# A change to a kernel

A Trainium2 kernel in raw Bass. Each change is traced through the code before it is run; then its result is given, and at the end why.

## The inputs

From the reference program:

~~~python
D_MODEL = 1024
BATCH = 1
SEQ = 512
DEPTH = 2
HEAD_DIM = 64
BLOCK = 128
DIFF_HEADS = 6
DIFF_QK_DIM = HEAD_DIM // 2
DIFF_V_DIM = HEAD_DIM
DIFF_WIDTH = DIFF_HEADS * DIFF_V_DIM
GMLP_GROUPS = 4
GMLP_GROUP_DIM = 64
GMLP_WIDTH = GMLP_GROUPS * GMLP_GROUP_DIM
CHUNK = 128
SWA_HEADS = 6
SWA_KV_HEADS = 2
SWA_GROUP = SWA_HEADS // SWA_KV_HEADS
SWA_WIDTH = SWA_HEADS * HEAD_DIM
WINDOW = 128
MIX_WIDTH = DIFF_WIDTH + GMLP_WIDTH + SWA_WIDTH
IN_SIZES = (DIFF_HEADS * 2 * DIFF_QK_DIM, DIFF_HEADS * 2 * DIFF_QK_DIM, DIFF_WIDTH,
            GMLP_WIDTH, GMLP_WIDTH,
            SWA_WIDTH, SWA_KV_HEADS * HEAD_DIM, SWA_KV_HEADS * HEAD_DIM)
IN_WIDTH = 384 + 384 + 384 + 256 + 256 + 384 + 128 + 128
D_FF = ((-(-8 * D_MODEL // 3) + 255) // 256) * 256
PLE_DIM = 256
N_ATTN_HEADS = DIFF_HEADS + SWA_HEADS
ALIBI_MAX_EXP = 8.0
EPS = 1e-6
NEG_INF = -1e30
RET_HEADS = 4
RET_DK = 128
RET_DV = 128
RET_CHUNK = 128
RET_THETA = 10000.0
DIL_HEADS = 8
DIL_DH = 64
def setup_inputs(seed=0):
    out = dict(first_inputs(seed))
    for name, value in second_inputs(seed + 1).items():
        if name != "x":
            out[name + "_2"] = value
    return out
def setup_inputs(seed=0):
    import zlib
    import numpy as np
    out = dict(_drawn_inputs(seed))
    spreads = {}
    factors = {'lam_q2': 6.723,
     'gmlp_ln_b': 4.587,
     'swa_sinks': 5.18,
     'g_ple_gate': 3.877,
     'ffn_pre_norm_2': 4.539,
     'gla_b_a_2': 5.654,
     'ffn_post_norm_2': 4.741}
    for name, (base, spread) in spreads.items():
        noise = np.random.default_rng([zlib.crc32(name.encode()), seed]).standard_normal(out[name].shape)
        drawn = base * np.exp(spread * noise) if base else spread * noise
        out[name] = __import__('jax').numpy.asarray(drawn.astype(out[name].dtype))
    for name, factor in factors.items():
        out[name] = (out[name] * factor).astype(out[name].dtype)
    return out
~~~

## The kernel

This version passes the check below. Parts that the changes do not touch are left out, as marked.

~~~python
import math
from contextlib import ExitStack
import numpy as np
import concourse.bass as bass
from concourse import mybir
F32 = mybir.dt.float32
F32R = mybir.dt.float32r
I32 = mybir.dt.int32
ACT = mybir.ActivationFunctionType
ALU = mybir.AluOpType
AX = mybir.AxisListType
P = 128
D = 1024
S = 512
KT = D // P
TB = S // P
# ... lines 17 to 20 left out
RING = 4
UNIT = 8 * P
DIFF_H, SWA_H, DIL_H, RET_H, GLA_H = 6, 6, 8, 4, 4
GLA_CHUNK = 64
GLA_DV = 256
AQ, AK, AV, BU, BV, CQ, CK, CV = 0, 3, 6, 9, 11, 13, 16, 17
# ... lines 27 to 32 left out
OUT, MISC = 5, 7
# ... lines 34 to 59 left out
        self.n, self.u0, self.e0, self.m0, self.moving = n, u0, e0, m0, moving
def plan():
    u, e, m, out = 0, len(LIN), 0, {}
    for name, n, banks, moving in linears():
# ... lines 64 to 67 left out
    at, n = {}, 0
# ... lines 69 to 75 left out
        at[name] = n
# ... lines 77 to 82 left out
def program(nc, x_in, p_in, weights, cols_in, gmlp_in, dist_in, ident_in, rotary_in,
            ret_dil_in, gla_in, wa2_in, y_out):
    lin, UNITS = plan()
    col_at, NCOL = column_layout()
    with ExitStack() as ctx:
        def sb(name, shape, dt=F32):
            return ctx.enter_context(nc.sbuf_tensor(name, shape, dt))
        def sem(name):
            return ctx.enter_context(nc.semaphore(name))
        x = sb("x", [P, KT, S])
        mvh = sb("mvh", [P, KT, S], F32R)
        mvl = sb("mvl", [P, KT, S], F32R)
        big = sb("big", [P, 28, S])
# ... lines 96 to 99 left out
        tab = sb("tab", [P, 2560])
        scr = sb("scr", [P, 10, S])
        cols = sb("cols", [P, NCOL])
        ident = sb("ident", [P, P])
# ... lines 104 to 107 left out
        g1, u1, s1 = scr[:, 0:2, :], scr[:, 2:4, :], scr[:, 4:6, :]
# ... lines 109 to 115 stand in the diff
            return scr[:, 3:10:3, :] if e else scr[:, 0:3, :]
        def diff_squares(t):
            return scr[:, 6, :] if t < 2 else big[:, 21, :]
        def window_cat(part, b):
            return part[:, 5:8, b * P:(b + 1) * P]
        diff_out = [big[:, 18 + t, :] for t in range(3)]
# ... lines 122 to 124 left out
        neg_max, row_sum = small[:, 48:64], small[:, 64:80]
        inv = small[:, 80:96]
        lam_s = small[:, 96:104]
# ... lines 128 to 130 left out
        osum, orstd, o_v, o_t = (small[:, 320 + 8 * i:328 + 8 * i] for i in range(4))
        norm_stats = diag[:, 0, 0:96]
        neg_sinks = small[:, 144:144 + SWA_H]
        sink_c = small[:, 160:168]
        decay = small[:, 168:200]
        var4, rstd4, neg_half = small[:, 128:132], small[:, 132:136], small[:, 136:137]
        diff_max, diff_sum = small[:, 256:264], small[:, 352:400]
        rec2, ratio = small[:, 300:304], small[:, 304:308]
        gvar = small[:, 308:312]
        ret_vars = small[:, 232:248]
        banks = [ctx.enter_context(nc.psum_tensor(f"bank{i}", [P, 512], F32)) for i in range(8)]
# ... lines 142 to 146 left out
        w_hi_ready, w_lo_ready, lo_by_dve = sem("w_hi_ready"), sem("w_lo_ready"), sem("lo_by_dve")
        unit_done, half_done = sem("unit_done"), sem("half_done")
        mv_free, mixed_free, mix_in_free = sem("mv_free"), sem("mixed_free"), sem("mix_in_free")
        out_done, last_out = sem("out_done"), sem("last_out")
        bank_free = sem("bank_free")
        mv_hi, mv_lo = sem("mv_hi"), sem("mv_lo")
# ... lines 153 to 163 left out
        vt_done, vt_copied = sem("vt_done"), sem("vt_copied")
        dil_scores, dil_scaled, dil_exp = sem("dil_scores"), sem("dil_scaled"), sem("dil_exp")
# ... lines 166 to 185 stand in the diff
        ret_var, ret_rstd, ret_shift = sem("ret_var"), sem("ret_rstd"), sem("ret_shift")
# ... lines 187 to 194 left out
        def ge(eng, s, v):
            if not isinstance(v, int) or v > 0:
                eng.wait_ge(s, v)
        def unit_loop(eng, n, body, tail=0):
# ... lines 199 to 215 left out
        def col(name, k=0, n=1):
            return cols[:, col_at[name] + k:col_at[name] + k + n]
# ... lines 218 to 229 left out
        class Group:
            def __init__(self, n):
# ... lines 232 to 239 left out
                self.banks = SCORE if self.diff else SCORE[0:2]
        DIFF_GROUPS = SWA_GROUPS = TB * 3
        GROUPS = [Group(n) for n in range(DIFF_GROUPS + SWA_GROUPS)]
# ... lines 243 to 250 stand in the diff
            last = 8 * (s - 8) - 1
            UNIT_SLOT[s] = max(n for n in range(SLOTS) if FIRST[n] <= last and sum(WORK[n]))
            UNIT_EARLY[s] = last < FIRST[UNIT_SLOT[s]] + WORK[UNIT_SLOT[s]][0]
        PLACE = {m: s for s, m in enumerate(A_TILES)}
        VT_SLOT = {3: 3, 4: 4, 13: 5}
# ... lines 256 to 271 stand in the diff
            return TB * l + b
        def pair(p):
            return GROUPS[p // 2], p % 2
# ... lines 275 to 283 left out
        def home_free(eng, l, p):
            g, e = pair(p)
            if g.diff and g.t:
# ... lines 287 to 294 stand in the diff
            if g.diff:
# ... lines 296 to 300 left out
        def sum_of(g, c):
            at = sum_at(g, c)
            return (diff_sum if g.diff else row_sum)[:, at:at + 1]
# ... lines 304 to 331 left out
        VT = {"a0": ([AV, AV + 1, AV + 2, BV, BV + 1, CV], 0), "a1": ([AV, AV + 1, AV + 2, BV, BV + 1, CV], 6),
# ... lines 333 to 342 left out
        DIRECT = {"final": KT - 1}
# ... lines 344 to 407 left out
        block = ctx.enter_context(nc.Block())
# ... lines 409 to 432 left out
        def _(pool):
# ... lines 434 to 458 left out
            chain = Chain(pool, pool_chain)
            def sub_norm(l, t):
# ... lines 461 to 488 stand in the diff
                    if UNIT_SLOT[s] == n:
                        splits(L.u0 + s + RING + 1)
                if n == 6:
# ... lines 492 to 508 stand in the diff
                i, m = s - 4, B_TILES[s]
                pool.wait_ge(bank_free, lin["b_mix_in0"].e0 + s + 1)
                nc.gpsimd.tensor_tensor(big[:, m, :], big[:, m, :], swapped[:, i % 2, :], ALU.add).then_inc(rotated, 1)
# ... lines 512 to 579 left out
            for l in range(LAYERS):
                a, out = lin[f"a_in{l}"], lin[f"a_out{l}"]
                if l == 0:
# ... lines 583 to 586 left out
                    splits(4)
                    add_squares("a_in0", 4, KT)
                    root("a_in0")
                splits(a.u0 + 9 + RING)
                for n in range(max(UNIT_SLOT.values()) + 1):
                    attention_slot(l, n)
                for k in range(SPLIT_FROM):
                    splits(out.u0 + RING + k + 1)
                    add_squares(f"a_out{l}", k, min(k + 1, SPLIT_FROM - 1))
# ... lines 596 to 633 left out
        def _(act):
# ... lines 635 to 713 left out
                def moved(k):
                    act.wait_ge(x_ready, XIN[name] + k + 1)
                    nc.scalar.activation(mvh[:, k, :], x[:, k, :], ACT.Copy, scale=col(f"b_post{l}", k)).then_inc(mv_hi, 1)
# ... lines 717 to 738 left out
            def ffn_out(name, in_name, tail=0):
# ... lines 740 to 748 left out
                if name[0] == "a":
                    l = int(name[-1])
                    act.wait_ge(p_loaded, 16 * (l + 1))
                    nc.scalar.activation(mvh[:, 4:6, :], y[:, 0:2, :], ACT.Copy).then_inc(p_hi, 1)
# ... lines 753 to 755 left out
                unit_loop(act, FT - 4, body)
# ... lines 757 to 769 stand in the diff
                def exps(p):
# ... lines 771 to 773 left out
                    nc.scalar.activation(e, e, ACT.Exp, scale=-1.0, bias=neg_max[:, at:at + 1],
                                         accum_out=row_sum[:, at:at + 1]).then_inc(dil_exp, 1)
                def copy_pt(p):
                    w = (dil_pair(p)[0] + 1) * P
                    act.wait_ge(dil_pt, p + 1)
                    if p >= 2:
                        act.wait_ge(dil_pv, p - 1)
                    nc.scalar.activation(ptile[:, p % 2, 0:w], banks[(0, 6)[p % 2]][:, 0:w],
                                         ACT.Copy).then_inc(dil_pt_copied, 1)
# ... lines 783 to 814 left out
            def ret_high(h):
                act.wait_ge(gated_ready, 2 * LAYERS + h + 1)
                nc.scalar.activation(mvh[:, h, :], ret_gated[:, h % 2, :], ACT.Copy).then_inc(mv_hi, 1)
            def attention_slot(l, n):
# ... lines 819 to 834 stand in the diff
                    home_free(act, l, p)
# ... lines 836 to 859 stand in the diff
                        exps(g, 0)
                        turned_value()
                        copy_pt(2 * n - 2)
# ... lines 863 to 890 stand in the diff
                        after_unit(L, 0, s)
            def transposed_value(key, i, bank=None):
                tiles, n0 = VT[key]
                act.wait_ge(vt_done, n0 + i + 1)
                nc.scalar.activation(big[:, tiles[i], :], (bank or banks[6 + i % 2])[:, :],
                                     ACT.Copy).then_inc(vt_copied, 1)
# ... lines 897 to 958 left out
            for l in range(LAYERS):
# ... lines 960 to 964 left out
                for s in range(9):
                    after_unit(L, 0, s)
                    if s == 5:
                        act.wait_ge(lam_sum, l + 1)
                        nc.scalar.activation(lam_s[:, 2:4], lam_s[:, 0:2], ACT.Exp).then_inc(lam_exp, 1)
                for i in range(3):
# ... lines 971 to 977 stand in the diff
# ... lines 978 to 980 left out
                    else:
                        act.wait_ge(unit_done, L.u0 + k + 1)
                    src = banks[BACK_A[i]][:, part(half)]
                    square(f"a_out{l}", i, src)
                    nc.scalar.activation(y[:, k, part(half)], src, ACT.Copy,
                                         scale=col(f"a_post{l}", k)).then_inc(y_scaled, 1)
# ... lines 987 to 1058 left out
        def _(dve):
# ... lines 1060 to 1185 left out
            def ffn_out(name, last_up):
# ... lines 1187 to 1201 left out
                with dve.Fori(0, (FT - 6) // RING) as t:
                    for j in range(RING):
# ... lines 1204 to 1210 stand in the diff
                src, i = banks[LIN[s % 4 if s < B_DENSE else s % 2]], s - 4
                dve.wait_ge(unit_done, L.u0 + s + 1)
                if not 0 <= i < 16:
                    nc.vector.tensor_tensor(big[:, m, :], src[:, :], rstd_b[:, :], ALU.mult).then_inc(bank_free, 1)
                    return
                cos, sin, step = (2, 3, 32) if i < 8 else (0, 1, 64)
# ... lines 1217 to 1302 left out
            def retention_tail():
# ... lines 1304 to 1306 left out
                ret_centre(3)
# ... lines 1308 to 1328 stand in the diff
                    if g.diff:
                        at = c
                        ge(dve, a_exp, ITEMS * l + g.item0 - 4 + c + 1 if g.n else 0)
                        bias, slope, first = diff_dist[:, 384 - g.qb * P:896 - g.qb * P], diff_slopes[h], 3e38
                    else:
                        p = 2 * g.n + c
                        at = p % 4
                        done = g.item0 + c - 3 if p >= DIFF_PAIRS + 4 else 4 * DIFF_GROUPS
# ... lines 1337 to 1356 stand in the diff
                            evacuate(l, s)
                if n == 0:
                    dve.wait_ge(tables, 16 * (2 * l + 2))
                if n < len(GROUPS):
                    g = GROUPS[n]
                    dve.wait_ge(a_scores, len(GROUPS) * l + n + 1)
                    for c in range(g.items):
# ... lines 1364 to 1370 stand in the diff
                    nc.vector.tensor_copy(diff_out[t], banks[OUT][:, :]).then_inc(o_taken, 1)
# ... lines 1372 to 1394 stand in the diff
                    dve.wait_ge(mv_hi, moved(l, f"d{m}") + 1)
                    nc.vector.scalar_tensor_tensor(out=mvl[:, m, :], in0=diff_out[m], scalar=col(f"g_sub{l}"),
                                                   in1=mvh[:, m, :].bitcast(F32), op0=ALU.mult,
                                                   op1=ALU.subtract).then_inc(mv_lo, 1)
# ... lines 1399 to 1411 left out
                if n in MIX:
# ... lines 1413 to 1432 stand in the diff
                prod = onorm[:, 0, 0:64].rearrange("p (a c) -> p a c", c=32)
                chain(nc.vector.tensor_tensor(prod, v[:, :, 0, :], v[:, :, 1, :], ALU.mult))
                nc.vector.reduce_sum(lam_s[:, 0:2], prod, AX.X).then_inc(lam_sum, 1)
# ... lines 1436 to 1463 left out
            def gmlp_low(l, g):
                dve.wait_ge(mv_hi, moved(l, f"g{g}") + 1)
                nc.vector.tensor_tensor(mvl[:, 3 + g, :], gtmp[:, g, :], mvh[:, 3 + g, :].bitcast(F32),
                                        ALU.subtract).then_inc(mv_lo, 1)
# ... lines 1468 to 1585 left out
            for l in range(LAYERS):
# ... lines 1587 to 1589 left out
                for s in range(9):
                    if s == 5:
                        lam(l)
# ... lines 1593 to 1599 stand in the diff
                mixed = post(f"a_mix{l}")
# ... lines 1601 to 1701 left out
        def _(pe):
# ... lines 1703 to 1943 left out
            def transpose_value(key, i, bank=None):
                tiles, n0 = VT[key]
                ge(pe, vt_copied, n0 + i - 1)
                for b in range(TB):
                    last = nc.tensor.transpose((bank or banks[6 + i % 2])[:, b * P:(b + 1) * P],
                                               big[:, tiles[i], b * P:(b + 1) * P], ident[:, :])
                last.then_inc(vt_done, 1)
# ... lines 1951 to 1985 left out
                def products(half):
                    if n >= len(B_WORK):
                        return
                    n0 = B_FIRST[n] + (B_WORK[n][0] if half else 0)
                    for i in range(n0, n0 + B_WORK[n][half]):
                        s, k = B_DENSE + i // 8, i % 8
                        if k == 0:
                            pe.wait_ge(w_lo_ready, L.u0 + s + 1)
                            pe.wait_ge(bank_free, L.e0 + s - 1)
                        last = three(banks[LIN[s % 2]], (L.u0 + s) % RING, k, k, k == 0, k == 7)
                        if k == 7:
                            last.then_inc(unit_done, 1)
# ... lines 1998 to 2091 left out
            def attention_slot(l, n):
# ... lines 2093 to 2108 left out
                    last.then_inc(a_scores, 1)
# ... lines 2110 to 2121 stand in the diff
                        else:
                            pt_ready(pe, l, p - 1 if p == DIFF_PAIRS else p - 2)
# ... lines 2124 to 2126 left out
                    last.then_inc(a_pt, 1)
                def products(half):
                    n0 = FIRST[n] + (WORK[n][0] if half else 0)
# ... lines 2130 to 2136 stand in the diff
                            pe.wait_ge(bank_free, L.e0 + s - 1)
# ... lines 2138 to 2143 stand in the diff
                    pe.wait_ge(bank_free, L.e0 + AV + 3)
                    transpose_value(f"a{l}", 2, banks[4])
# ... lines 2146 to 2153 stand in the diff
                        pe.wait_ge(a_scaled, ITEMS * l + 4 * DIFF_GROUPS)
# ... lines 2155 to 2172 stand in the diff
                    products(1)
                    if n in DIFF_SPREAD:
# ... lines 2175 to 2199 stand in the diff
                    for e in range(2):
                        last = nc.tensor.matmul(banks[OUT][64 * e:64 * e + 64, :], tok(AV + t, kb, 64 * e, 64),
                                                diff_probs(e)[:, kb, :], start=(kb == 0), stop=(kb == TB - 1))
                last.then_inc(a_pv, 1)
            def diff_turn(l, t):
                pe.wait_ge(osq_ready, 3 * l + t + 1)
                if t == 2:
                    pe.wait_ge(mix_taken, 2 * l + 2)
                for b in range(TB):
                    last = nc.tensor.transpose(diff_bank(t)[:, b * P:(b + 1) * P],
                                               diff_squares(t)[:, b * P:(b + 1) * P], ident[:, :])
                last.then_inc(osq_turned, 1)
            def diff_spread(l, t):
                pe.wait_ge(orstd_wide, 3 * l + t + 1)
                for b in range(TB):
                    last = nc.tensor.transpose(diff_bank(t)[:, b * P:(b + 1) * P],
                                               diff_squares(t)[:, b * P:(b + 1) * P], ident[:, :])
                last.then_inc(orstd_spread, 1)
            def weigh_window(l, qb):
                p = DIFF_PAIRS + 6 * qb + 4
                pt_ready(pe, l, p)
# ... lines 2221 to 2230 stand in the diff
                        last = nc.tensor.matmul(banks[OUT][64 * e:64 * e + 64, 0:3 * P], tok(CV, kb0 + i, 64 * e, 64),
# ... lines 2232 to 2269 stand in the diff
                        pe.wait_ge(w_lo_ready, out.u0 + i + 1)
# ... lines 2271 to 2478 left out
    at, n = column_layout()
# ... lines 2480 to 2508 left out
    diff = -np.abs(p - (np.arange(896)[None] - 384)).astype(np.float32)
# ... lines 2510 to 2558 left out
~~~

## The check

Each version is built for the chip and then run in the instruction-level simulator with its race detector on. The run must end, and the outputs must be finite and agree with the reference within bounds. A version can fail by a data race, a semaphore race, a deadlock, NaN or inf, wrong values, a read of memory that it has not written, or a refusal by the build. The simulator fills memory that was never written with NaN and refuses most reads of bytes that still belong to an earlier tile.

## Change 1, to the kernel above

~~~diff
--- before.py
+++ after.py
@@ -109,7 +109,6 @@
         sq = scr[:, 6:10, :]
         scaled, expo = y[:, 0:4, :], y[:, 4:8, :]
         comb, ptile, onorm = scr[:, 0:2, :], scr[:, 2:4, :], scr[:, 4:6, :]
-        window_rows, window_out = scr[:, 5, 0:3 * P], scr[:, 4, 0:3 * P]
         def diff_probs(e):
             return big[:, 20 + 4 * e:24 + 4 * e, :]
         def window_probs(e):
@@ -166,20 +165,20 @@
         dil_pt, dil_pt_copied, dil_pv = sem("dil_pt"), sem("dil_pt_copied"), sem("dil_pv")
         dil_normed, dil_turned = sem("dil_normed"), sem("dil_turned")
         a_scores, a_scaled, a_exp = sem("a_scores"), sem("a_scaled"), sem("a_exp")
-        rec_ready, ratio_ready, e2_ready, probs_ready = (sem("rec_ready"), sem("ratio_ready"), sem("e2_ready"),
-                                                         sem("probs_ready"))
+        rec_ready, ratio_ready, probs_even, probs_odd = (sem("rec_ready"), sem("ratio_ready"), sem("probs_even"),
+                                                         sem("probs_odd"))
         a_pt, a_pt_act, a_pt_dve, a_pv = sem("a_pt"), sem("a_pt_act"), sem("a_pt_dve"), sem("a_pv")
         o_taken, diff_normed = sem("o_taken"), sem("diff_normed")
         osq_turned, orstd_wide, orstd_spread = sem("osq_turned"), sem("orstd_wide"), sem("orstd_spread")
-        window_rec, window_spread, window_copied = sem("window_rec"), sem("window_spread"), sem("window_copied")
+        window_rec, window_weighed = sem("window_rec"), sem("window_weighed")
+        in_row = sem("in_row")
         gvar_ready, grstd_ready, gnorm_ready = sem("gvar_ready"), sem("grstd_ready"), sem("gnorm_ready")
         mix_taken = sem("mix_taken")
         osq_sums, osq_rstd = sem("osq_sums"), sem("osq_rstd")
         pool_chain = sem("pool_chain")
-        osq_ready, onorm_ready = sem("osq_ready"), sem("onorm_ready")
+        osq_ready = sem("osq_ready")
         gated_ready, mixer_gates = sem("gated_ready"), sem("mixer_gates")
         lam_sum, lam_exp = sem("lam_sum"), sem("lam_exp")
-        sink_sum, sink_exp = sem("sink_sum"), sem("sink_exp")
         vn_ready, mixed_done = sem("vn_ready"), sem("mixed_done")
         rstd_spread, tables_scaled, rotated = sem("rstd_spread"), sem("tables_scaled"), sem("rotated")
         ret_scores, ret_decayed, ret_pv = sem("ret_scores"), sem("ret_decayed"), sem("ret_pv")
@@ -243,8 +242,8 @@
         PAIRS, DIFF_PAIRS = 2 * len(GROUPS), 2 * DIFF_GROUPS
         ITEMS = GROUPS[-1].item0 + GROUPS[-1].items
         SLOTS = len(GROUPS) + 1
-        WORK = ([(3, 3)] * 5 + [(0, 0)] + [(3, 3)] * 3 + [(0, 0)] + [(3, 3)] * 3 + [(1, 1)] * 3 + [(0, 0)] * 4
-                + [(1, 1)] * 5)
+        WORK = ([(3, 3)] * 5 + [(1, 2)] + [(3, 3)] * 3 + [(1, 2), (3, 2), (3, 2), (2, 2), (0, 0), (1, 1), (1, 1), (0, 0)]
+                + [(1, 1), (1, 0), (0, 1), (1, 1), (1, 0), (0, 1), (1, 0), (1, 0)])
         FIRST = [sum(a + b for a, b in WORK[:n]) for n in range(len(WORK) + 1)]
         UNIT_SLOT, UNIT_EARLY = {}, {}
         for s in range(9, 18):
@@ -256,16 +255,16 @@
         DIFF_PV = {5: 0, 9: 1, 13: 2}
         DIFF_SQUARE = {6: 0, 10: 1, 14: 2}
         DIFF_TURN = {6: 0, 10: 1, 15: 2}
-        DIFF_SUM = {7: 0, 11: 1, 15: 2}
-        DIFF_SPREAD = {8: 0, 12: 1, 16: 2}
-        DIFF_OUT = {16: 0, 17: 1, 18: 2}
+        DIFF_SUM = {6: 0, 10: 1, 15: 2}
+        DIFF_SPREAD = {8: 0, 12: 1, 17: 2}
+        DIFF_OUT = {14: 0, 15: 1, 19: 2}
         SWA_PV = {16: 0, 19: 1, 22: 2}
-        SWA_ON = {16: 0, 19: 1, 22: 2, 24: 3}
-        SWA_SPREAD = {17: 0, 20: 1, 23: 2}
-        SWA_OUT = {19: 0, 22: 1, 24: 2}
+        SWA_OUT = {17: 0, 20: 1, 23: 2}
         MIX = {13: 0, 14: 1}
-        GATE = {15: 0, 17: 1}
-        A_ORDER = ["d0", "g0", "d1", "d2", "g1", "w0", "w1", "w2", "w3"]
+        GATE = {15: 0, 16: 1}
+        GATE_OUT = {17: 0, 18: 1}
+        OUT_TILES = ((0, "d0"), (1, "d1"), (3, "g0"), (4, "g1"), (2, "d2"))
+        A_ORDER = ["d0", "d1", "w0", "g0", "g1", "d2", "w1", "w2", "w3"]
         def moved(l, what):
             return lin[f"a_out{l}"].m0 + A_ORDER.index(what)
         def w_block(l, b):
@@ -287,8 +286,15 @@
                 eng.wait_ge(a_pv, 7 * l + g.t)
             if not g.diff and g.qb:
                 eng.wait_ge(a_pv, 7 * l + 3 + g.qb)
+        def pt_by_act(p):
+            return p < DIFF_PAIRS or p % 2 == 0
         def pt_ready(eng, l, p):
-            eng.wait_ge(a_pt_dve if p % 2 else a_pt_act, len(GROUPS) * l + p // 2 + 1)
+            if p < DIFF_PAIRS:
+                eng.wait_ge(a_pt_act, 36 * l + p + 1)
+            elif p % 2 == 0:
+                eng.wait_ge(a_pt_act, 36 * l + DIFF_PAIRS + (p - DIFF_PAIRS) // 2 + 1)
+            else:
+                eng.wait_ge(a_pt_dve, 12 * l + (p - DIFF_PAIRS) // 2 + 1)
         def diff_bank(t):
             return banks[OUT if t < 2 else MISC]
         def max_of(g, c):
@@ -461,28 +467,33 @@
                 n = 3 * l + t
                 l1 = diff_sum[:, 16 * t:16 * t + 16:2]
                 pool.wait_ge(osq_sums, n + 1)
-                ge(pool, orstd_wide, n)
                 chain(nc.gpsimd.tensor_tensor(o_t, l1, l1, ALU.mult))
                 chain(nc.gpsimd.tensor_scalar(o_t, o_t, EPS, None, ALU.mult))
                 chain(nc.gpsimd.tensor_scalar(o_v, osum, 1.0 / 64, None, ALU.mult))
                 chain(nc.gpsimd.tensor_tensor(o_v, o_v, o_t, ALU.add))
-                nc.gpsimd.tensor_tensor(orstd, o_v, neg_half.broadcast_to([P, 8]), ALU.pow).then_inc(osq_rstd, 1)
+                chain(nc.gpsimd.tensor_tensor(orstd, o_v, neg_half.broadcast_to([P, 8]), ALU.pow))
+                nc.gpsimd.tensor_copy(diff_squares(t).rearrange("p (g d) -> p g d", d=64),
+                                      orstd.unsqueeze(2).broadcast_to([P, 8, 64])).then_inc(orstd_wide, 1)
             def attention_slot(l, n):
                 L = lin[f"a_in{l}"]
+                if n == 12:
+                    gmlp_rows(l, 1)
                 if n < DIFF_GROUPS:
                     g = GROUPS[n]
-                    for e in range(2):
-                        r = DIFF_PAIRS * l + 2 * n + e
-                        at = 2 * (n % 2) + e
-                        pool.wait_ge(rec_ready, r + 1)
-                        nc.gpsimd.tensor_scalar(ratio[:, at:at + 1], sum_of(g, 2 * e), rec2[:, at:at + 1],
-                                                lam_s[:, 4:5], ALU.mult, ALU.mult).then_inc(ratio_ready, 1)
+                    at = 2 * (n % 2) + 1
+                    pool.wait_ge(rec_ready, DIFF_GROUPS * l + n + 1)
+                    chain(nc.gpsimd.tensor_scalar(ratio[:, at:at + 1], sum_of(g, 2), rec2[:, at:at + 1],
+                                                  lam_s[:, 4:5], ALU.mult, ALU.mult))
+                    chain(nc.gpsimd.tensor_scalar(expo[:, 3, :], expo[:, 3, :], ratio[:, at:at + 1], None, ALU.mult))
+                    ge(pool, a_pt, PAIRS * l + 2 * n if n else 0)
+                    nc.gpsimd.tensor_tensor(comb[:, 1, :], expo[:, 2, :], expo[:, 3, :], ALU.add).then_inc(probs_odd, 1)
+                elif n < len(GROUPS):
+                    g = GROUPS[n]
                     for e in range(2):
                         p = 2 * n + e
-                        pool.wait_ge(e2_ready, DIFF_PAIRS * l + p + 1)
-                        ge(pool, a_pt, PAIRS * l + p - 1 if p >= 2 else 0)
-                        nc.gpsimd.tensor_tensor(comb[:, e, :], expo[:, 2 * e, :], expo[:, 2 * e + 1, :],
-                                                ALU.add).then_inc(probs_ready, 1)
+                        pool.wait_ge(window_rec, 24 * l + p - DIFF_PAIRS + 1)
+                        nc.gpsimd.tensor_scalar(expo[:, p % 4, 0:g.w], expo[:, p % 4, 0:g.w], rec2[:, p % 4:p % 4 + 1],
+                                                None, ALU.mult).then_inc(window_weighed, 1)
                 if n in DIFF_SUM:
                     sub_norm(l, DIFF_SUM[n])
                 for s in UNIT_SLOT:
@@ -492,17 +503,19 @@
                     pool.wait_ge(gvar_ready, l + 1)
                     nc.gpsimd.tensor_tensor(sm_y[:, 8:8 + TB], gvar, neg_half.broadcast_to([P, TB]),
                                             ALU.pow).then_inc(grstd_ready, 1)
-                if n in (9, 10):
-                    pool.wait_ge(gnorm_ready, TB * (l + 1))
-                    row, op = (tab[:, 0:256], ALU.mult) if n == 9 else (tab[:, 256:512], ALU.add)
-                    for m in range(2):
-                        vn = big[:, BV + m, :].rearrange("p (b c) -> p b c", c=P)
-                        last = nc.gpsimd.tensor_tensor(vn, vn, row[:, m * P:(m + 1) * P].unsqueeze(1).broadcast_to(
-                            [P, TB, P]), op)
-                        if n == 10 and m:
-                            last.then_inc(vn_ready, 1)
-                        else:
-                            chain(last)
+                if n == 9:
+                    gmlp_rows(l, 0)
+            def gmlp_rows(l, step):
+                pool.wait_ge(gnorm_ready, TB * (l + 1))
+                row, op = (tab[:, 256:512], ALU.add) if step else (tab[:, 0:256], ALU.mult)
+                for m in range(2):
+                    vn = big[:, BV + m, :].rearrange("p (b c) -> p b c", c=P)
+                    last = nc.gpsimd.tensor_tensor(vn, vn, row[:, m * P:(m + 1) * P].unsqueeze(1).broadcast_to(
+                        [P, TB, P]), op)
+                    if step and m:
+                        last.then_inc(vn_ready, 1)
+                    else:
+                        chain(last)
             def scale_table(i):
                 nc.gpsimd.tensor_tensor(y[:, i, :], y[:, i, :], rstd_b[:, :], ALU.mult).then_inc(tables_scaled, 1)
             def rotate(s):
@@ -757,13 +770,11 @@
                 for f in range(FT - 4, FT - max(tail, 1)):
                     after_unit(L, 0, f)
             def window_high(l, b):
-                act.wait_ge(onorm_ready, w_block(l, b) + 1)
-                nc.scalar.activation(window_cat(mvh, b), window_out.rearrange("p (a b) -> p a b", b=P),
+                act.wait_ge(a_pv, 7 * l + 3 + b + 1)
+                if b == 0:
+                    act.wait_ge(unit_done, lin[f"a_in{l}"].u0 + 18)
+                nc.scalar.activation(window_cat(mvh, b), banks[OUT][:, 0:3 * P].rearrange("p (a b) -> p a b", b=P),
                                      ACT.Copy).then_inc(mv_hi, 1)
-            def window_copy(l, b):
-                act.wait_ge(window_spread, w_block(l, b) + 1)
-                ge(act, onorm_ready, w_block(l, b))
-                nc.scalar.activation(window_rows, banks[MISC][:, 0:3 * P], ACT.Copy).then_inc(window_copied, 1)
             def mixer_slot(n):
                 L = lin["b_mix_in0"]
                 r = n - DIL_GROUPS
@@ -819,16 +830,16 @@
                 def exps(g, c):
                     act.wait_ge(a_scaled, ITEMS * l + g.item0 + c + 1)
                     if g.diff:
-                        at = c
-                        ge(act, probs_ready, DIFF_PAIRS * l + 2 * g.n - 1 + c // 2)
+                        at, w = c, g.w
+                        ge(act, probs_odd if c // 2 else probs_even, DIFF_GROUPS * l + g.n)
                     else:
                         p = 2 * g.n + c
-                        at = p % 4
+                        at, w = p % 4, g.w + 1
                         if p < DIFF_PAIRS + 4:
-                            act.wait_ge(probs_ready, DIFF_PAIRS * (l + 1))
+                            act.wait_ge(probs_odd if at // 2 else probs_even, DIFF_GROUPS * (l + 1))
                         else:
                             act.wait_ge(a_pt, PAIRS * l + p - 3)
-                    nc.scalar.activation(expo[:, at, 0:g.w], scaled[:, at, 0:g.w], ACT.Exp, scale=-1.0,
+                    nc.scalar.activation(expo[:, at, 0:w], scaled[:, at, 0:w], ACT.Exp, scale=-1.0,
                                          bias=max_of(g, c), accum_out=sum_of(g, c)).then_inc(a_exp, 1)
                 def copy_pt(p):
                     act.wait_ge(a_pt, PAIRS * l + p + 1)
@@ -836,24 +847,21 @@
                     nc.scalar.activation(pt_home(p), pt_source(p), ACT.Copy).then_inc(a_pt_act, 1)
                 def turned_value():
                     if n in VT_SLOT:
-                        transposed_value(f"a{l}", VT_SLOT[n], banks[4])
-                def weigh(p):
-                    at = p % 4
-                    act.wait_ge(ratio_ready, DIFF_PAIRS * l + p + 1)
-                    e2 = expo[:, 2 * (p % 2) + 1, :]
-                    nc.scalar.activation(e2, e2, ACT.Copy, scale=ratio[:, at:at + 1]).then_inc(e2_ready, 1)
+                        transposed_value(f"a{l}", VT_SLOT[n], banks[OUT if n < DIFF_GROUPS else 4])
                 L = lin[f"a_in{l}"]
+                if n in DIFF_SQUARE:
+                    t = DIFF_SQUARE[n]
+                    act.wait_ge(o_taken, 3 * l + t + 1)
+                    nc.scalar.activation(diff_squares(t), diff_out[t], ACT.Square).then_inc(osq_ready, 1)
                 if n < DIFF_GROUPS:
                     g = GROUPS[n]
                     exps(g, 0)
                     exps(g, 1)
                     exps(g, 2)
-                    turned_value()
                     if n:
                         copy_pt(2 * n - 2)
                     exps(g, 3)
-                    weigh(2 * n)
-                    weigh(2 * n + 1)
+                    turned_value()
                 else:
                     if n < len(GROUPS):
                         g = GROUPS[n]
@@ -863,28 +871,20 @@
                         exps(g, 1)
                     else:
                         copy_pt(2 * n - 2)
-                    if n > DIFF_GROUPS and GROUPS[n - 1].t == 2:
-                        act.wait_ge(sink_sum, l * TB + GROUPS[n - 1].qb + 1)
-                        nc.scalar.activation(sink_c[:, 0:SWA_H], sink_c[:, 0:SWA_H], ACT.Exp).then_inc(sink_exp, 1)
-                if n in DIFF_SQUARE:
-                    t = DIFF_SQUARE[n]
-                    act.wait_ge(o_taken, 3 * l + t + 1)
-                    nc.scalar.activation(diff_squares(t), diff_out[t], ACT.Square).then_inc(osq_ready, 1)
+                if n and pt_by_act(2 * n - 1):
+                    copy_pt(2 * n - 1)
                 if n in DIFF_OUT:
                     m = DIFF_OUT[n]
                     act.wait_ge(diff_normed, 3 * l + m + 1)
-                    if m == 0:
-                        act.wait_ge(unit_done, L.u0 + 18)
+                    act.wait_ge(in_row, 7 * l + m + 1)
                     nc.scalar.activation(mvh[:, m, :], diff_out[m], ACT.Copy,
                                          scale=col(f"g_sub{l}")).then_inc(mv_hi, 1)
-                if n in SWA_SPREAD:
-                    window_copy(l, SWA_SPREAD[n])
                 if n in SWA_OUT:
-                    b = SWA_OUT[n]
-                    window_high(l, b)
-                if n - 1 in GATE:
-                    g = GATE[n - 1]
+                    window_high(l, SWA_OUT[n])
+                if n in GATE_OUT:
+                    g = GATE_OUT[n]
                     act.wait_ge(gated_ready, 2 * l + g + 1)
+                    act.wait_ge(in_row, 7 * l + 3 + g + 1)
                     nc.scalar.activation(mvh[:, 3 + g, :], gtmp[:, g, :], ACT.Copy).then_inc(mv_hi, 1)
                 for s in UNIT_SLOT:
                     if UNIT_SLOT[s] == n:
@@ -971,7 +971,6 @@
                     transposed_value(f"a{l}", i, banks[4 + i % 2])
                 for n in range(SLOTS):
                     attention_slot(l, n)
-                window_copy(l, TB - 1)
                 window_high(l, TB - 1)
                 L = lin[f"a_out{l}"]
                 def out_taken(i):
@@ -1204,7 +1203,7 @@
                         body(t, 6 + j)
             def window_low(l, b):
                 dve.wait_ge(mv_hi, moved(l, f"w{b}") + 1)
-                nc.vector.tensor_tensor(window_cat(mvl, b), window_out.rearrange("p (a b) -> p a b", b=P),
+                nc.vector.tensor_tensor(window_cat(mvl, b), banks[OUT][:, 0:3 * P].rearrange("p (a b) -> p a b", b=P),
                                         window_cat(mvh, b).bitcast(F32), ALU.subtract).then_inc(mv_lo, 1)
             def mixer_unit(s):
                 L, m = lin["b_mix_in0"], B_TILES[s]
@@ -1308,21 +1307,6 @@
                 for h in (2, 3):
                     ret_gate(h)
                     ret_low(h)
-            def window_sums(l, b):
-                block = w_block(l, b)
-                H = SWA_H
-                dve.wait_ge(sink_exp, l * TB + b + 1)
-                ge(dve, window_spread, block)
-                ls = row_sum[:, 8 * (b % 2):8 * (b % 2) + H]
-                chain(nc.vector.tensor_tensor(sink_c[:, 0:H], sink_c[:, 0:H], ls, ALU.add))
-                nc.vector.reciprocal(window_rows.rearrange("p (t e d) -> p t e d", e=2, d=64),
-                                     sink_c[:, 0:H].rearrange("p (e t) -> p t e", e=2).unsqueeze(3).broadcast_to(
-                                         [P, 3, 2, 64])).then_inc(window_rec, 1)
-            def window_normalised(l, b):
-                dve.wait_ge(a_pv, 7 * l + 3 + b + 1)
-                dve.wait_ge(window_copied, w_block(l, b) + 1)
-                nc.vector.tensor_tensor(window_out, banks[OUT][:, 0:3 * P], window_rows,
-                                        ALU.mult).then_inc(onorm_ready, 1)
             def attention_slot(l, n):
                 def scale_scores(g, c):
                     h = g.heads[c // 2 if g.diff else c]
@@ -1337,20 +1321,37 @@
                         dve.wait_ge(a_exp, ITEMS * l + done)
                         c0 = (g.kb0 - g.qb + 1) * P
                         bias, slope, first = swa_dist[:, c0:c0 + g.w], swa_slopes[h], neg_sinks[:, h:h + 1]
+                        nc.vector.tensor_copy(scaled[:, at, g.w:g.w + 1], first)
                     nc.vector.tensor_tensor_reduce(out=scaled[:, at, 0:g.w], in0=banks[g.banks[c]][:, 0:g.w], in1=bias,
                                                    scale=-float(slope), scalar=first, op0=ALU.add, op1=ALU.min,
                                                    accum_out=max_of(g, c)).then_inc(a_scaled, 1)
-                def reciprocal_sum(p):
-                    g, e = pair(p)
-                    at = p % 4
-                    dve.wait_ge(a_exp, ITEMS * l + g.item0 + 2 * e + 2)
-                    if p >= 4:
-                        dve.wait_ge(ratio_ready, DIFF_PAIRS * l + p - 3)
-                    nc.vector.reciprocal(rec2[:, at:at + 1], sum_of(g, 2 * e + 1)).then_inc(rec_ready, 1)
+                def weigh_even():
+                    at = 2 * (n % 2)
+                    dve.wait_ge(a_exp, ITEMS * l + g.item0 + 2)
+                    chain(nc.vector.reciprocal(rec2[:, at:at + 1], sum_of(g, 1)))
+                    chain(nc.vector.tensor_scalar(ratio[:, at:at + 1], sum_of(g, 0), rec2[:, at:at + 1], lam_s[:, 4:5],
+                                                  ALU.mult, ALU.mult))
+                    ge(dve, a_pt, PAIRS * l + 2 * n - 1 if n else 0)
+                    nc.vector.scalar_tensor_tensor(out=comb[:, 0, :], in0=expo[:, 1, :], scalar=ratio[:, at:at + 1],
+                                                   in1=expo[:, 0, :], op0=ALU.mult, op1=ALU.add).then_inc(probs_even, 1)
+                def reciprocal_odd():
+                    at = 2 * (n % 2) + 1
+                    dve.wait_ge(a_exp, ITEMS * l + g.item0 + 4)
+                    if n >= 2:
+                        dve.wait_ge(probs_odd, DIFF_GROUPS * l + n - 1)
+                    nc.vector.reciprocal(rec2[:, at:at + 1], sum_of(g, 3)).then_inc(rec_ready, 1)
+                def window_reciprocal(c):
+                    at = (2 * n + c) % 4
+                    dve.wait_ge(a_exp, ITEMS * l + g.item0 + c + 1)
+                    nc.vector.reciprocal(rec2[:, at:at + 1], sum_of(g, c)).then_inc(window_rec, 1)
                 def copy_pt(p):
                     dve.wait_ge(a_pt, PAIRS * l + p + 1)
                     home_free(dve, l, p)
                     nc.vector.tensor_copy(pt_home(p), pt_source(p)).then_inc(a_pt_dve, 1)
+                def normalise(t):
+                    dve.wait_ge(orstd_spread, 3 * l + t + 1)
+                    dve.wait_ge(o_taken, 3 * l + t + 1)
+                    nc.vector.tensor_tensor(diff_out[t], diff_bank(t)[:, :], diff_out[t], ALU.mult).then_inc(diff_normed, 1)
                 def units(early):
                     for s in UNIT_SLOT:
                         if UNIT_SLOT[s] == n and UNIT_EARLY[s] == early:
@@ -1364,7 +1365,9 @@
                         scale_scores(g, c)
                 units(True)
                 if n < DIFF_GROUPS:
-                    reciprocal_sum(2 * n)
+                    weigh_even()
+                elif n < len(GROUPS):
+                    window_reciprocal(0)
                 if n in DIFF_PV:
                     t = DIFF_PV[n]
                     dve.wait_ge(a_pv, 7 * l + t + 1)
@@ -1372,23 +1375,11 @@
                 if n in DIFF_SUM:
                     t = DIFF_SUM[n]
                     dve.wait_ge(osq_turned, 3 * l + t + 1)
-                    ge(dve, osq_rstd, 3 * l + t)
+                    ge(dve, orstd_wide, 3 * l + t)
                     nc.vector.reduce_sum(osum, diff_bank(t)[:, :].rearrange("p (g d) -> p g d", d=64),
                                          AX.X).then_inc(osq_sums, 1)
-                if n in SWA_ON:
-                    window_sums(l, SWA_ON[n])
-                if n in DIFF_SPREAD:
-                    t = DIFF_SPREAD[n]
-                    dve.wait_ge(osq_rstd, 3 * l + t + 1)
-                    nc.vector.tensor_copy(diff_squares(t).rearrange("p (g d) -> p g d", d=64),
-                                          orstd.unsqueeze(2).broadcast_to([P, 8, 64])).then_inc(orstd_wide, 1)
-                if n in SWA_SPREAD:
-                    window_normalised(l, SWA_SPREAD[n])
-                if n in DIFF_SPREAD:
-                    t = DIFF_SPREAD[n]
-                    dve.wait_ge(orstd_spread, 3 * l + t + 1)
-                    dve.wait_ge(o_taken, 3 * l + t + 1)
-                    nc.vector.tensor_tensor(diff_out[t], diff_bank(t)[:, :], diff_out[t], ALU.mult).then_inc(diff_normed, 1)
+                if n in DIFF_SPREAD and n >= DIFF_GROUPS:
+                    normalise(DIFF_SPREAD[n])
                 if n in DIFF_OUT:
                     m = DIFF_OUT[n]
                     dve.wait_ge(diff_normed, 3 * l + m + 1)
@@ -1413,20 +1404,17 @@
                     gmlp_mixed(l, MIX[n])
                 if n in GATE:
                     gmlp_gate(l, GATE[n])
-                if n - 1 in GATE:
-                    gmlp_low(l, GATE[n - 1])
+                if n in GATE_OUT:
+                    gmlp_low(l, GATE_OUT[n])
                 if n < DIFF_GROUPS:
-                    reciprocal_sum(2 * n + 1)
-                if n:
+                    reciprocal_odd()
+                elif not pt_by_act(2 * n - 1):
                     copy_pt(2 * n - 1)
+                if n in DIFF_SPREAD and n < DIFF_GROUPS:
+                    normalise(DIFF_SPREAD[n])
+                if DIFF_GROUPS <= n < len(GROUPS):
+                    window_reciprocal(1)
                 units(False)
-                if n < len(GROUPS) and not g.diff and g.t == 2:
-                    dve.wait_ge(a_scaled, ITEMS * l + g.item0 + 2)
-                    at = 8 * (g.qb % 2)
-                    if g.qb:
-                        dve.wait_ge(window_rec, w_block(l, g.qb))
-                    nc.vector.tensor_tensor(sink_c[:, 0:SWA_H], neg_max[:, at:at + SWA_H],
-                                            col(f"sinks{l}", 0, SWA_H), ALU.add).then_inc(sink_sum, 1)
             def lam(l):
                 init = 0.8 - 0.6 * math.exp(-0.3 * l)
                 v = col(f"lam{l}", 0, 128).rearrange("p (a b c) -> p a b c", b=2, c=32)
@@ -1593,7 +1581,6 @@
                     evacuate(l, s)
                 for n in range(SLOTS):
                     attention_slot(l, n)
-                window_normalised(l, TB - 1)
                 window_low(l, TB - 1)
                 variance(f"a_out{l}", 0)
                 dve.wait_ge(y_scaled, 11 * l + 8)
@@ -2110,12 +2097,12 @@
                 def transpose_probs(p):
                     g, e = pair(p)
                     if g.diff:
-                        pe.wait_ge(probs_ready, DIFF_PAIRS * l + p + 1)
+                        pe.wait_ge(probs_odd if e else probs_even, DIFF_GROUPS * l + g.n + 1)
                         src = comb[:, e, :]
                         if p:
                             pt_ready(pe, l, p - 1)
                     else:
-                        pe.wait_ge(a_exp, ITEMS * l + g.item0 + e + 1)
+                        pe.wait_ge(window_weighed, 24 * l + p - DIFF_PAIRS + 1)
                         src = expo[:, p % 4, :]
                         if p == DIFF_PAIRS + 1:
                             pe.wait_ge(a_scaled, ITEMS * l + 4 * DIFF_GROUPS)
@@ -2130,7 +2117,7 @@
                     for i in range(n0, n0 + WORK[n][half]):
                         s, k = 9 + i // 8, i % 8
                         if s > 17:
-                            partial(l, (i - 72) // 5, (i - 72) % 5, (i - 72) % 5 + 1)
+                            partial(l, i % 2, [OUT_TILES[(i - 72) // 2]])
                             continue
                         if k == 0:
                             pe.wait_ge(w_lo_ready, L.u0 + s + 1)
@@ -2138,6 +2125,8 @@
                         last = three(banks[LIN[s % 2]], (L.u0 + s) % RING, k, k, k == 0, k == 7)
                         if k == 7:
                             last.then_inc(unit_done, 1)
+                        elif s == 17:
+                            last.then_inc(in_row, 1)
                 if n < len(GROUPS):
                     scores(n)
                 if n == 0:
@@ -2146,8 +2135,11 @@
                 if n in VT_SLOT:
                     i = VT_SLOT[n]
                     pe.wait_ge(bank_free, L.e0 + PLACE[VT[f"a{l}"][0][i]] + 1)
-                    pt_ready(pe, l, 2 * n - 3)
-                    transpose_value(f"a{l}", i, banks[4])
+                    if n < DIFF_GROUPS:
+                        pe.wait_ge(vt_copied, 6 * l + i)
+                    else:
+                        pt_ready(pe, l, 2 * n - 3)
+                    transpose_value(f"a{l}", i, banks[OUT if n < DIFF_GROUPS else 4])
                 if n in MIX:
                     g = MIX[n]
                     if g == 0:
@@ -2155,18 +2147,14 @@
                     else:
                         pe.wait_ge(mix_taken, 2 * l + 1)
                     gmlp(l, g)
-                if n in SWA_PV:
-                    weigh_window(l, SWA_PV[n])
-                if n in SWA_SPREAD:
-                    window_rows_of(l, SWA_SPREAD[n])
                 even, odd = 2 * n - 2, 2 * n - 1
                 if n <= DIFF_GROUPS:
                     products(0)
                     if n in DIFF_PV:
                         weigh_diff(l, DIFF_PV[n])
+                    if n in DIFF_TURN:
+                        diff_turn(l, DIFF_TURN[n])
                     if n:
-                        if n in VT_SLOT:
-                            pe.wait_ge(vt_copied, 6 * l + VT_SLOT[n] + 1)
                         if n == 1:
                             pe.wait_ge(vt_copied, 6 * l + 3)
                         transpose_probs(even)
@@ -2175,25 +2163,27 @@
                         diff_spread(l, DIFF_SPREAD[n])
                     if n:
                         transpose_probs(odd)
-                    if n in DIFF_TURN:
-                        diff_turn(l, DIFF_TURN[n])
                     return
                 if n in DIFF_PV:
                     weigh_diff(l, DIFF_PV[n])
                 if n in DIFF_TURN:
                     diff_turn(l, DIFF_TURN[n])
+                if n in DIFF_SPREAD:
+                    diff_spread(l, DIFF_SPREAD[n])
+                products(0)
+                if n in SWA_PV:
+                    weigh_window(l, SWA_PV[n])
                 for p in (even, odd):
-                    if p == DIFF_PAIRS and n in VT_SLOT:
-                        pe.wait_ge(vt_copied, 6 * l + VT_SLOT[n] + 1)
+                    if p == DIFF_PAIRS:
+                        pe.wait_ge(vt_copied, 6 * l + 6)
                     transpose_probs(p)
-                    products(p % 2)
-                    if n in DIFF_SPREAD and p == even:
-                        diff_spread(l, DIFF_SPREAD[n])
+                    if p == even:
+                        products(1)
             def weigh_diff(l, t):
                 pt_ready(pe, l, 8 * t + 6)
                 pt_ready(pe, l, 8 * t + 7)
                 if t == 0:
-                    pe.wait_ge(vt_copied, 6 * l + 3)
+                    pe.wait_ge(vt_copied, 6 * l + 5)
                 else:
                     pe.wait_ge(diff_normed, 3 * l + t)
                 for kb in range(TB):
@@ -2221,10 +2211,9 @@
                 pt_ready(pe, l, p + 1)
                 if qb == 0:
                     pe.wait_ge(vt_copied, 6 * l + 6)
-                    pe.wait_ge(diff_normed, 3 * l + 2)
                     pe.wait_ge(o_taken, 3 * (l + 1))
                 else:
-                    pe.wait_ge(onorm_ready, w_block(l, qb))
+                    pe.wait_ge(mv_lo, moved(l, f"w{qb - 1}") + 1)
                 kb0, kb1 = max(0, qb - 1), min(TB, qb + 2)
                 for i in range(kb1 - kb0):
                     for e in range(2):
@@ -2232,38 +2221,27 @@
                                                 window_probs(e)[:, i, 0:3 * P], start=(i == 0),
                                                 stop=(i == kb1 - kb0 - 1))
                 last.then_inc(a_pv, 1)
-            def window_rows_of(l, qb):
-                pe.wait_ge(window_rec, w_block(l, qb) + 1)
-                if qb == 0:
-                    pe.wait_ge(diff_normed, 3 * (l + 1))
-                else:
-                    pe.wait_ge(window_copied, w_block(l, qb))
-                for t in range(3):
-                    last = nc.tensor.transpose(banks[MISC][:, t * P:(t + 1) * P],
-                                               window_rows[:, t * P:(t + 1) * P], ident[:, :])
-                last.then_inc(window_spread, 1)
-            def partial(l, i, k0, k1):
+            def partial(l, i, tiles):
                 out = lin[f"a_out{l}"]
-                if k0 == 0:
-                    pe.wait_ge(w_lo_ready, out.u0 + i + 1)
-                    if i < 2:
-                        pe.wait_ge(bank_free, lin[f"a_in{l}"].e0 + 17 + i)
-                for k in range(k0, k1):
-                    if i == 0 and k < 5:
-                        pe.wait_ge(mv_lo, moved(l, ("d0", "d1", "d2", "g0", "g1")[k]) + 1)
+                for k, moving in tiles:
+                    if k == 0:
+                        pe.wait_ge(w_lo_ready, out.u0 + i + 1)
+                        if i < 2:
+                            pe.wait_ge(bank_free, lin[f"a_in{l}"].e0 + 17 + i)
+                    pe.wait_ge(mv_lo, moved(l, moving) + 1)
                     last = three(banks[BACK_A[i]], (out.u0 + i) % RING, k, k, k == 0, k == KT - 1)
-                if k1 == KT:
+                if k == KT - 1:
                     last.then_inc(unit_done, 1)
             def attention_tail(l):
+                last_tiles = [(5, "w3"), (6, "w3"), (7, "w3")]
                 pe.wait_ge(a_scaled, ITEMS * (l + 1))
-                window_rows_of(l, TB - 1)
-                partial(l, 2, 0, 5)
+                partial(l, 2, OUT_TILES[0:2])
                 weigh_window(l, TB - 1)
-                partial(l, 3, 0, 5)
-                pe.wait_ge(mv_lo, moved(l, "w3") + 1)
+                partial(l, 2, OUT_TILES[2:])
+                partial(l, 3, OUT_TILES)
                 for i in range(RING):
-                    partial(l, i, 5, KT)
-                partial(l, RING, 0, KT)
+                    partial(l, i, last_tiles)
+                partial(l, RING, [*OUT_TILES, *last_tiles])
                 out = lin[f"a_out{l}"]
                 def product(i, k, half):
                     if k == 0 and half == 0:
~~~

### Trace

1. Hunks in order.
- Layout: `window_rows` and `window_out` go.
- Semaphores: `probs_even`, `probs_odd`, `window_weighed` and `in_row` come in. `e2_ready`, `window_spread`, `window_copied`, `onorm_ready` and the sink pair go.
- Schedule: `WORK`, `DIFF_SUM`, `DIFF_SPREAD`, `DIFF_OUT`, `SWA_OUT`, `GATE`, `GATE_OUT`, `OUT_TILES` and `A_ORDER` change.
- `pt_ready`: ACT counts 36 per layer, DVE 12.
- Pool: it does the odd diff pair, scales `expo` for window pairs, widens `orstd`, and `gmlp_rows` moves.
- ACT: `window_high` reads `banks[OUT]`, `exps` is one column wider for windows, VT in the diff slots goes through `OUT`, and all diff probability copies are here.
- DVE: sink column in `scaled`, `weigh_even`, `window_reciprocal`, `normalise`.
- PE: new waits, `in_row`, `partial` by tile list, and `window_rows_of` goes.

2. Tables. `WORK` has 5+1+3+8+8 = 25 entries, equal to `SLOTS`. `FIRST` runs 0, 6, 12, 18, 24, 30, 33, 39, 45, 51, 54, 59, 64, 68, 68, 70, 72, 72, 74, 75, 76, 78, 79, 80, 81, and ends at 82. That is 72 unit products plus 10 partials, and `OUT_TILES` has 5 tiles for 2 outputs. `UNIT_SLOT` for s = 9..17, with `last` = 7, 15, 23, 31, 39, 47, 55, 63, 71, gives slots 1, 2, 3, 5, 7, 8, 10, 11, 15. The bank waits `L.e0 + s - 1` close: s=14 starts at item 40 in slot 7 and needs unit 12, evacuated in slot 5. s=17 starts at item 64 in slot 12 and needs unit 15, evacuated in slot 10.

3. Diff pairs. Is `comb[:, 0, :]` overwritten early? `weigh_even` waits `a_pt` at 2n-1, so pair 2n-2 is turned. Pool waits 2n for `comb[:, 1, :]`, so pair 2n-1 is turned. For `expo`, `exps` of c=0,1 waits `probs_even` >= n and c=2,3 waits `probs_odd` >= n. Both close. Does `weigh_even` in slot n wait in a cycle? PE turns pair 2n-2 in slot n and needs `probs_even` of slot n-1 and the copy of pair 2n-3, the last ACT copy of slot n-1. No cycle.

4. Is `rec2[:, 1]` free at slot 12, c=1? Pool reads it for n=10. The window `scale_scores` waits for `a_exp` at 48, whose group-11 item c=2 waited for `probs_odd` >= 11, so n=10 is finished. Closed.

5. Sink column. `scaled` holds negated scores, and the added column holds `neg_sinks`. With `scale=-1.0` and the bias, Exp gives exp(sink - max), so `accum_out` is the full denominator. `g.w + 1` is at most 385 of 512. The copy comes after the `a_exp` wait and before the DVE instruction that increments `a_scaled`. The Trainium skill's VectorE page (DVE Perf Modes) says the next op waits for the pipe to empty but warns that this is no read-after-write fence; the column's reader is ACT, behind the later instruction's semaphore. The remaining doubt is small.

6. Copy counts. ACT copies 0..23 and then even window pairs: pair 24 is count 25, and `pt_ready` asks 24+0+1 = 25. DVE copies 25, 27, ..., 47, which is 12. At n=12 `pt_by_act(23)` is true, so DVE copies nothing. Agreement.

7. Norms. For t=0: PV in slot 5, square in 6, turn in 6 before the transposes, sum in 6, spread in 8. PE slot 6 turns before pair 10, and the square needs only `o_taken` of slot 5. For t=2: 13, 14, 15, 15, 17. `osum` is rewritten only after `orstd_wide` >= 3l+t. The widening copy on Pool follows a chained `pow`. Closed.

8. Moving tiles. ACT slots give d0 14, d1 15, w0 then g0 17, g1 18, d2 19, w1 20, w2 23, then w3, matching `A_ORDER`. `in_row` counts k=0..6 of unit 17, so `mvh[:, 0, :]` is freed by item 64 in slot 12. w0 waits for `unit_done` of all 18 units. The OUT bank is freed for the next window by `mv_lo` of the previous one: weigh 1 in slot 19 needs w0 of slot 17.

9. Who increments `window_weighed`, and how often? The only increment is in Pool's `attention_slot`, under `elif n < len(GROUPS)`: two per slot, for n = 12..23, 24 per layer if every slot runs. PE waits in `transpose_probs`: `pe.wait_ge(window_weighed, 24 * l + p - DIFF_PAIRS + 1)` for p = 24..47.

10. How many slots does Pool run? Its layer loop is printed and untouched by the diff: `for n in range(max(UNIT_SLOT.values()) + 1): attention_slot(l, n)`. ACT and DVE use `for n in range(SLOTS)`. By step 2, `max(UNIT_SLOT.values())` is 15: for `last` = 71, `FIRST[15]` = 70 qualifies and `FIRST[16]` = 72 does not. Pool therefore runs n = 0..15. Before the change this sufficed, because Pool had only diff groups, sums to slot 15 and splits.

11. By hand, layer 0. Pool at n = 12, 13, 14, 15 handles pairs 24..31, so `window_weighed` ends at 8. It then goes to `splits(out.u0 + RING + k + 1)` and the sums for `a_out0`. PE slot 16 turns pairs 30 and 31 with waits 7 and 8, which pass. PE slot 17 has even = 32 and waits for 32-24+1 = 9. Could a later layer supply it? Pool reaches layer 1 only after `add_squares` of `a_out0`, and that projection's units end in PE's `attention_tail`, after slot 24. PE is stuck in slot 17, so 9 never comes.

12. Spread of the stall. `a_pt` stops at 32. DVE `copy_pt(33)` in slot 18 waits for 34, and ACT `copy_pt(32)` in slot 17 waits for 33. All stop, with no output from layer 0.

13. Tail, briefly. `partial(l, 2, OUT_TILES[0:2])` comes after `a_scaled` is complete, as in the old order, and the last tiles wait for w3. `BACK_A` is left out. It is never reached anyway.

14. Weighing. The missing increments are certain on every schedule and come in the first layer. The possible race at the sink column is weak, and no earlier fault was found. The forecast is a hang: PE waits for `window_weighed` >= 9 while Pool has left its attention loop after slot 15 with the count at 8.

Verdict before the run: it deadlocks (chance of passing: 3 in 100).

### Result

The version deadlocked.

~~~text
DeadlockException: Deadlock detected!
simulate(): machine quiescent with 9 timeline(s) still parked — deadlock:
  Core 0: ACT waits for PE, PE waits for PL, PL waits for ACT.
  The program has branches, so an instruction said to be still to come may never run.
  Core 0: ACT is stuck at I-1895 (EventSemaphore, just before kernel.py:847): a_pt (Sem168) is 32 and must be >= 33. PE I-9192 (Matmult, kernel.py:2112) would add 1, but comes 3 instructions after I-9189, where PE is stuck; 63 more instructions would add to it.
  Core 0: PE is stuck at I-9189 (EventSemaphore, just before kernel.py:2112): window_weighed (Sem178) is 8 and must be >= 9. PL I-776 (TensorScalarPtr, kernel.py:495) would add 1, but comes 254 instructions after I-356, where PL is stuck; 7 more instructions would add to it.
  Core 0: PL is stuck at I-356 (TensorTensor, kernel.py:444): w_hi_ready (Sem117) is 22 and must be >= 23. ACT I-1977 (Activation, kernel.py:651) would add 1, but comes 54 instructions after I-1895, where ACT is stuck; 226 more instructions would add to it.
  Core 0: SP is stuck at I-18769 (FusedRegOps, just before kernel.py:418): w_lo_ready (Sem118) is 22 and must be >= 23. PL I-356 (TensorTensor, kernel.py:444) would add 1, but PL is stuck at it; 154 more instructions would add to it.
  Core 0: DVE is stuck at I-5293 (TensorTensor, kernel.py:1206)
~~~

## Trying a fix

Steps 10 and 11 of the trace found this fault: PE I-9189 waits for `window_weighed` >= 9 and reads 8, while PL has gone on to I-356, where `w_hi_ready` is 22. The bound `max(UNIT_SLOT.values()) + 1` must become one that covers every group.

~~~diff
--- before.py
+++ after.py
@@ -602,5 +602,5 @@
                     root("a_in0")
                 splits(a.u0 + 9 + RING)
-                for n in range(max(UNIT_SLOT.values()) + 1):
+                for n in range(len(GROUPS)):
                     attention_slot(l, n)
                 for k in range(SPLIT_FROM):
~~~

Pool now visits n = 0..23, so `window_weighed` gains 24 per layer and PE's largest wait is met. Slots 16 to 23 add only window scaling, since no split or norm sum falls there. The splits up to `out.u0 + RING` are already made in slot 15, and the next needs the tail anyway. The new order of OUT tiles and the direct reads of `banks[OUT]` run for the first time past slot 17, and left-out bank lists remain a risk. Chance of passing: 82 in 100.

The patched version passed the check.

The run confirms that Pool's bound was the only fault that the check met; the patched version was not run on a chip. The patch cures the fault and takes back no part of the change.

In the forecast, "run for the first time past slot 17" is late. PE makes its first `partial` in slot 17 before pair 32, and ACT's first `window_high` also stands in slot 17.

## Why change 1 failed

The deciding rule comes from the code: the increments that a wait needs must be issued, and must not stand behind work that depends on the waiter getting past that wait. The old kernel had the same bound of 15, but Pool did no window work there. A chip would hang too, since the cycle lies in the kernel's own waits; the Trainium skill's page on debugging hangs lists unsatisfiable waits as a cause.

The trace in hindsight. The forecast of the hang was right, and steps 9 to 11 decided it.

Step 10, "Pool had only diff groups, sums to slot 15 and splits": Pool also did the `gvar` power in slot 6 and the gMLP rows in slots 9 and 10; the bound of 15 still sufficed.

Step 12, "DVE `copy_pt(33)` in slot 18": 2n - 1 = 33 gives slot 17. DVE was parked at a `TensorTensor` that, by its line number, is the one in `window_low`, likely for w0; the place of that call in the slot is left out.

Step 13, "It is never reached anyway": `BACK_A` is reached. `FIRST[17]` = 72 and `WORK[17]` = (1, 1), so `products(0)` calls `partial` before pair 32. The second partial of slot 17, those of later slots and `attention_tail` are not reached.

The pass of the patched version settles the sink-column doubt of step 5 for the simulator only.

To carry over. When a change gives an engine new per-slot work that increments a semaphore, compare that engine's own slot-loop bound with the last slot whose increment another engine waits for. That wait may stand in a later slot: PE takes pairs 46 and 47 in slot 24, but Pool scales them in slot 23.
